# A change to a kernel

A Trainium2 kernel in raw Bass. Each change is traced through the code before it is run; then its result is given, and at the end why.

## The inputs

From the reference program:

~~~python
D_MODEL = 1024
BATCH = 1
SEQ = 256
DEPTH = 1
CHUNK = 64
N_META = 16
BLOCK = math.gcd(N_META, CHUNK)
N_MIXERS = 2
N_LAYERS_A = (DEPTH + N_MIXERS - 1) // N_MIXERS
N_LAYERS_B = DEPTH // N_MIXERS
EPS = 1e-6
D_FF = 2816
A_HEADS = 8
A_DK = D_MODEL // 2 // A_HEADS
A_DV = D_MODEL // A_HEADS
A_CONV = 4
A_QK = A_HEADS * A_DK
A_V = A_HEADS * A_DV
A_COLS = 2 * A_QK + 2 * A_V + 2 * A_HEADS
B_HEADS = 8
B_DK = 128
B_DV = D_MODEL // B_HEADS
B_F = B_HEADS * B_DK
B_I = B_HEADS * B_DV
B_COLS = 2 * B_F + 2 * B_I
DEPTH_2 = 2
HEAD_DIM = 64
N_ATT_HEADS = 8
ATT_WIDTH = N_ATT_HEADS * HEAD_DIM
N_CONV_GROUPS = 8
CONV_WIDTH = 512
MIX_WIDTH = ATT_WIDTH + CONV_WIDTH
IN_COLS = 4 * ATT_WIDTH + 4 * CONV_WIDTH
CONV_K = 3
DILATED_CONFIGS = ((128, 1), (512, 4), (2048, 16))
NUM_BUCKETS = 32
MAX_DISTANCE = 1024
Q_BLOCK = 128
_drawn_inputs = setup_inputs
def setup_inputs(seed=0):
    out = dict(first_inputs(seed))
    for name, value in second_inputs(seed + 1).items():
        if name != "x":
            out[name + "_2"] = value
    return out
def setup_inputs(seed=0):
    import zlib
    import numpy as np
    out = dict(_drawn_inputs(seed))
    spreads = {}
    factors = {'a_conv_b': 3.932, 'rel_bias_2': 3.425, 'post_norm_g_2': 4.11}
    for name, (base, spread) in spreads.items():
        noise = np.random.default_rng([zlib.crc32(name.encode()), seed]).standard_normal(out[name].shape)
        drawn = base * np.exp(spread * noise) if base else spread * noise
        out[name] = __import__('jax').numpy.asarray(drawn.astype(out[name].dtype))
    for name, factor in factors.items():
        out[name] = (out[name] * factor).astype(out[name].dtype)
    return out
~~~

## The kernel

This version passes the check below. Parts that the changes do not touch are left out, as marked.

~~~python
from contextlib import ExitStack
from functools import partial
import numpy as np
import concourse.bass as bass
from concourse import mybir
F32 = mybir.dt.float32
F32R = mybir.dt.float32r
ALU = mybir.AluOpType
ACT = mybir.ActivationFunctionType
AX_X = mybir.AxisListType.X
P = 128
D = 1024
KT = D // P
S = 256
NMETA = 16
T = S + NMETA
DFF = 2816
NF = DFF // P
NH = 8
EPS = 1e-6
NEG = -1.0e30
CH = 1024
NB_FFN = 2 * NF + NF
NB_A = 25 + 8
NB_L = 40
NCHUNK = 2 * NB_FFN + NB_A + 2 * NB_L
NADA = 48
V_NG = 0
V_CW = V_NG + 48
V_CB = V_CW + 32
V_BADA = V_CB + 8
V_PRE = V_BADA + 48
V_POST = V_PRE + 16
V_CW2 = V_POST + 16
V_C = V_CW2 + 24
V_GB = V_C + 8
NVEC = V_GB + 2
C_ID = 0
C_ONE = C_ID + 128
C_MASK = C_ONE + 128
C_E3 = C_MASK + 272
C_FOLD = C_E3 + 8
NCONST = C_FOLD + 128
def bucket_of(rel):
    n = np.abs(rel)
    nf = np.maximum(n, 1).astype(np.float32)
    large = 8 + (np.log(nf / np.float32(8)) / np.float32(np.log(1024 / 8)) * np.float32(8)).astype(np.int32)
    large = np.minimum(large, 15)
    return np.where(rel > 0, 16, 0) + np.where(n < 8, n, large)
def shape_constants():
# ... lines 51 to 57 left out
    c[:, C_FOLD:C_FOLD + 128] = np.tile(np.eye(32), (4, 4))
    rel = np.arange(-255, 256)
    mult = (np.abs(rel) <= 64).astype(np.float64) + (rel % 4 == 0) + (rel % 16 == 0)
# ... lines 61 to 64 left out
class Eng:
    def __init__(self, sem):
        self.sem, self.n, self.ops, self.seen = sem, 0, [], {}
    def wait(self, *marks):
        for m in marks:
            if m is not None and self.seen.get(id(m[0]), 0) < m[1]:
                self.seen[id(m[0])] = m[1]
                self.ops.append((None, m))
    def __call__(self, fn, *after):
        self.wait(*after)
        self.n += 1
        self.ops.append((fn, (self.sem, 1)))
        return (self.sem, self.n)
    def quiet(self, fn, *after):
        self.wait(*after)
        self.ops.append((fn, None))
    def dma(self, fn, mark, *after):
        self.wait(*after)
        self.ops.append((fn, (mark[0], 16)))
        return mark
    def replay(self, eng):
        for fn, m in self.ops:
            if fn is None:
                eng.wait_ge(m[0], m[1])
            elif m is None:
                fn()
            else:
                fn().then_inc(m[0], m[1])
def build(nc, xT, wst, wada, vec, cst, tab, rb, outT):
    ctx = ExitStack()
    with ctx:
        def sb(name, shape, dt=F32, c=ctx):
            return c.enter_context(nc.sbuf_tensor(name, shape, dt))
        def sem(name):
            return ctx.enter_context(nc.semaphore(name))
        NRAW, NW, NADR = 5, 5, 3
        raw = sb("raw", [P, NRAW, CH])
        w1 = sb("w1", [P, NW, CH], F32R)
        w2 = sb("w2", [P, NW, CH], F32R)
        hT = sb("hT", [P, KT, T])
        u1 = sb("u1", [P, KT, T], F32R)
        u2 = sb("u2", [P, KT, T], F32R)
        yg = sb("yg", [P, KT, T])
# ... lines 108 to 116 left out
        tmp = sb("tmp", [P, 4, T])
# ... lines 118 to 130 left out
        ps = ctx.enter_context(nc.psum_tensor("ps", [P, 8, 512], F32))
# ... lines 132 to 141 left out
        drt = nc.dram_tensor("bias_rows", [NH, 512], F32)
        m_x = []
        def load_x(q):
            m_x.extend(2 * [sp.dma(partial(nc.sync.dma_start, hT[:, 2 * q:2 * q + 2, :], xT[:, 2 * q:2 * q + 2, :]),
                                   (s_x[q], 16))])
        st = {"load": 0, "split": 0, "use": 0}
        used, split, freed, upper = {}, {}, {}, {}
        landed = {}
        def load():
            c = st["load"]
            st["load"] += 1
            m = (s_raw[c % NRAW], 16 * (c // NRAW + 1))
            landed[c] = sp.dma(partial(nc.sync.dma_start, raw[:, c % NRAW, :], wst[c]), m, freed.get(c - NRAW))
        def advance(upto):
            while st["split"] <= min(upto, NCHUNK - 1):
                c = st["split"]
                st["split"] += 1
                while st["load"] < min(c + NRAW, NCHUNK):
                    load()
                r, a, b = raw[:, c % NRAW, :], w1[:, c % NW, :], w2[:, c % NW, :]
                m = upper[c] = act(partial(nc.scalar.copy, a, r), landed[c], used.get(c - NW))
                split[c] = freed[c] = dve(partial(nc.vector.tensor_tensor, b, r, a.bitcast(F32), ALU.subtract),
                                          m, landed[c], used.get(c - NW))
        def chunk(ahead=NW - 1):
            c = st["use"]
            st["use"] += 1
            if ahead:
                advance(c + ahead)
            pe.wait(split[c])
            return c
        def done_chunk(c, mark):
            used[c] = mark
        free = {b: None for b in range(8)}
        rot = [0]
        def take():
            b = rot[0] % 4
            rot[0] += 1
            return b
        def tile_products(out, c, kt, x1, x2, first, last, mark):
            o = (kt % 8) * P
            a, b = w1[:, c % NW, o:o + P], w2[:, c % NW, o:o + P]
            pe.quiet(partial(nc.tensor.matmul, out, a, x1, start=first, stop=False))
            pe.quiet(partial(nc.tensor.matmul, out, a, x2, start=False, stop=False))
            f = partial(nc.tensor.matmul, out, b, x1, start=False, stop=last)
            return pe(f) if mark else pe.quiet(f)
        HB = 3
        ready = []
        def head(x1, x2, n, high, low, order=range(KT), hook=None, nb=HB):
            c_ = [chunk(0 if i else NW - 1) for i in range(nb)]
            b_ = [take() for _ in range(nb)]
            pe.wait(*[free[b] for b in b_])
            if high is um1:
                dense(6)
            order = list(order)
            for i, kt in enumerate(order[:KT - 1]):
# ... lines 197 to 200 left out
                for b, c in zip(b_, c_):
                    for w in (w1, w2):
                        pe.quiet(partial(nc.tensor.matmul, ps[:, b, 0:n], w[:, c % NW, o:o + P], x1[:, kt, :],
                                         start=i == 0 and w is w1, stop=False))
                pe.wait(low[kt])
                for b, c in zip(b_, c_):
# ... lines 207 to 212 left out
            for b, c in zip(b_, c_):
                m = tile_products(ps[:, b, 0:n], c, kt, x1[:, kt, :], x2[:, kt, :], False, True, True)
                done_chunk(c, m)
                ready.append((b, m))
        def block(x1, x2, n, mid=None, at=KT - 2, ahead=NW - 1):
            if ready:
# ... lines 219 to 222 left out
            for kt in range(KT):
                if mid and kt == at:
                    mid()
                m = tile_products(ps[:, b, 0:n], c, kt, x1[:, kt, :], x2[:, kt, :], kt == 0, kt == KT - 1,
# ... lines 227 to 229 left out
        def row_of_tiles(n_out, n_k, x1, x2, n, evac, after, paired=True):
# ... lines 231 to 237 left out
            for j in range(n_out):
                b = take()
                pe.wait(free[b])
                for kt in range(n_k):
                    if j == n_out - 1 and n == T and kt in (8, 12, 16):
                        first_boundary_sums(kt // 4 - 2)
                    elif j == n_out - 1 and n == S and kt == n_k // 2:
                        early_sums(n, paired)
                    pe.wait(after[kt] if j == 0 else None)
# ... lines 247 to 253 left out
                evac(j, b, m)
        ad = {"load": 0, "use": 0}
        sb_acc, sb_adr = {}, []
        ada_used, ada_land, acc_m = {}, {}, {}
        def ada_load():
            k = ad["load"]
            ad["load"] += 1
            adr = sb_adr[k // 24]
            ada_land[k] = sp.dma(partial(nc.sync.dma_start, adr[:, k % NADR, :], wada[k]),
                                 (s_ada[k % NADR], 16 * (k // NADR + 1)), ada_used.get(k - NADR))
        def ada_step(acc, guard=None):
            k = ad["use"]
            ad["use"] += 1
            kt, third = (k % 24) // 3, k % 3
            a, w, c = acc[:, 1024 * third:1024 * third + 1024], sb_adr[k // 24][:, k % NADR, :], cact[:, kt:kt + 1]
# ... lines 269 to 276 left out
        def ada_fold(third, acc, tr):
            a = slice(1024 * third, 1024 * third + 1024)
            m = dve(partial(nc.vector.transpose, tr[:, a], acc[:, a]), acc_m[third])
            part_m[third] = dve(partial(nc.vector.tensor_reduce, part[:, 32 * third:32 * third + 32],
                                        tr[:, a].rearrange("p (c f) -> p c f", f=32), AX_X, ALU.add),
                                m, part_m.get("used"))
        def ada_sums(l):
            pe.wait(free[4], m_fold, *[part_m[t] for t in range(3)])
            m = pe(partial(nc.tensor.matmul, ps[:, 4, 256:352], cs[:, C_FOLD:C_FOLD + 128], part[:, :], start=True,
                           stop=True))
            part_m["used"] = m
            for a in range(4):
                p = slice(32 * a, 32 * a + 32)
                mm = dve(partial(nc.vector.tensor_tensor, mod[p, 24 * l:24 * l + 24], ps[p, 4, 256 + a:352:4],
                                 vc[p, V_BADA + 24 * l:V_BADA + 24 * l + 24], ALU.add), m, m_vec)
            free[4] = mod_m[l] = mm
        def warm(count):
            pe.wait(free[4], m_cst)
            for _ in range(count):
                pe.quiet(partial(nc.tensor.matmul, ps[:, 4, 0:128], ones, ones, start=True, stop=True))
        def dense(count):
            pe.wait(free[4], m_dz)
            for _ in range(count):
                pe.quiet(partial(nc.tensor.matmul, ps[:, 4, 0:256], dz[:, 0:128], dz[:, :], start=True, stop=True))
        mod_m, part_m = {}, {}
        sqr, sgr, hyr = [None] * 4, [None] * 2, [None] * 2
        state = {"sqi": 0}
        def tok_tiles(n):
            return [(0, 128), (128, 256)] + ([(256, 272)] if n == T else [])
        def sum_tiles(n):
            return [(16, 144), (144, 272), (0, 16)] if n == T else [(0, 128), (128, 256)]
        SUM_Y, SUM_G, SUM_C = (0, 2, 4), (1, 3, 5), (0, 1, 2)
        def column_sums(bank, src, n, w, cols, first, last, *after):
            pe.wait(*after, free[bank] if first else None)
            tt = sum_tiles(n)
            nw = w[1] - w[0]
            for j, (a, e) in enumerate(tt):
                f = partial(nc.tensor.matmul, ps[0:e - a, bank, cols[j]:cols[j] + nw], src[:, a:e],
                            wts[:, w[0]:w[1]], start=(first and j == 0), stop=last, skip_group_check=True)
                m = pe(f) if j == len(tt) - 1 else pe.quiet(f)
            return m
        W_ONE, W_TWO = (0, 1), (1, 2)
        late = []
        def evac_tile(src, n, off, k, gain, gw, after, paired):
            i, i2 = state["sqi"] % 4, state["sqi"] % 2
            state["sqi"] += 1
            h, y = hT[:, k, off:off + n], yg[:, k, 0:n]
            to_yg = partial(nc.scalar.mul, y, src, gain)
            last = k == KT - 1
            pooled = not paired or gw
            if k == 0 and pooled:
                state["ya"] = act(partial(nc.scalar.activation, sqa[:, 0, 0:n], src, ACT.Square), after,
                                  state.get("early"))
                if paired:
                    state["ga"] = act(partial(nc.scalar.activation, sqa[:, 1, 0:n], src, ACT.Square, scale=gain))
            else:
                q = act(partial(nc.scalar.activation, sq[:, i, 0:n], src, ACT.Square), after, sqr[i])
            if not pooled:
                w = (W_MIX + 2 * k, W_MIX + 2 * k + 2)
                def row_sums():
                    sqr[i] = state["sum"] = column_sums(7, sq[:, i, :], n, w, SUM_Y, k == 0, last, q)
                if not last:
                    late.append(row_sums)
            elif 0 < k and not last:
                sqr[i] = state["ya"] = pool(partial(nc.gpsimd.tensor_tensor, sqa[:, 0, 0:n], sqa[:, 0, 0:n],
                                                    sq[:, i, 0:n], ALU.add), q, state["ya"])
                if paired:
                    q = act(partial(nc.scalar.activation, sqg[:, i2, 0:n], src, ACT.Square, scale=gain), sgr[i2])
                    sgr[i2] = state["ga"] = pool(partial(nc.gpsimd.tensor_tensor, sqa[:, 1, 0:n], sqa[:, 1, 0:n],
                                                         sqg[:, i2, 0:n], ALU.add), q, state["ga"])
            if not last:
                my = act(to_yg, after)
                if paired and k == 0:
                    state["ca"] = dve(partial(nc.vector.tensor_tensor, sqa[:, 2, 0:n], y, h, ALU.mult), my,
                                      state.get("early"))
                elif paired:
                    c = dve(partial(nc.vector.tensor_tensor, hyg[:, i2, 0:n], y, h, ALU.mult), my, hyr[i2])
                    hyr[i2] = state["ca"] = dve(partial(nc.vector.tensor_tensor, sqa[:, 2, 0:n], sqa[:, 2, 0:n],
                                                        hyg[:, i2, 0:n], ALU.add), c, state["ca"])
                return my
            c = None
            if not paired:
                warm(2)
                sqr[i] = state["sum"] = column_sums(7, sq[:, i, :], n, W_ONE, SUM_Y, False, True, q)
            else:
                if n == T:
                    dense(4)
                else:
                    state["early"] = column_sums(5, sqa[:, 2, :], n, W_TWO, SUM_C, True, False, state["ca"])
                if pooled:
                    sqr[i] = state["sum"] = column_sums(7, sq[:, i, :], n, gw, SUM_Y, False, True, q)
                else:
                    row_sums()
                c = dve(partial(nc.vector.scalar_tensor_tensor, hyg[:, i2, 0:n], src, gain, h, ALU.mult,
                                ALU.mult), q, hyr[i2])
                hyr[i2] = state["sum_c"] = column_sums(5, hyg[:, i2, :], n, W_TWO, SUM_C, False, True, c)
            return act(to_yg, after, c)
        def early_sums(n, paired):
            while late:
                late.pop(0)()
            if "ya" in state:
                column_sums(7, sqa[:, 0, :], n, W_ONE, SUM_Y, True, False, state.pop("ya"))
                state["early"] = (pe.sem, pe.n)
                if paired:
                    state["early"] = column_sums(7, sqa[:, 1, :], n, W_ONE, SUM_G, False, False, state["ga"])
        def first_boundary_sums(part):
            if part == 0:
                state["early"] = column_sums(7, sqa[:, 0, :], T, W_ONE, SUM_Y, True, False, state.pop("ya"))
            elif part == 1:
                state["early"] = column_sums(7, sqa[:, 1, :], T, W_ONE, SUM_G, False, False, state["ga"])
            else:
                state["early"] = column_sums(5, sqa[:, 2, :], T, W_TWO, SUM_C, True, False, state["ca"])
        def spread(bank, n, col, m):
            for j, (a, e) in enumerate(sum_tiles(n)):
                mm = pe(partial(nc.tensor.transpose, ps[:, bank, a:e], col[0:e - a, j:j + 1].broadcast_to([e - a, P]),
                                cs[0:e - a, C_ID:C_ID + e - a]), m, free[bank])
            return mm
        def rms_first(n, eps_of, fill=None):
            nt = len(sum_tiles(n))
            if eps_of is None:
                m = dve(partial(nc.vector.tensor_scalar, sst[:, 0:2], ps[:, 7, 0:4:2], EPS, None, ALU.add),
                        state["sum"], state.get("pow"))
            else:
                m = dve(partial(nc.vector.tensor_tensor, sst[:, 0:2], ps[:, 7, 0:4:2], eps_of[:, 0:2], ALU.add),
                        state["sum"], state.get("pow"))
                if nt == 3:
                    m = dve(partial(nc.vector.tensor_tensor, sst[0:16, 2:3], ps[0:16, 7, 4:5], eps_of[0:16, 2:3],
                                    ALU.add))
            m1 = state["pow"] = pool(partial(nc.gpsimd.tensor_tensor, rst[:, 0:nt], sst[:, 0:nt], eps3[:, 0:nt],
                                             ALU.pow), m, m_eps, state.get("bc"))
            mc = dve(partial(nc.vector.tensor_copy, sums[:, 0:4], ps[:, 7, 0:4]))
            if nt == 3:
                mc = dve(partial(nc.vector.tensor_copy, sums[0:16, 4:6], ps[0:16, 7, 4:6]))
            free[7] = mc
            mc = dve(partial(nc.vector.tensor_copy, sums[:, 6:8], ps[:, 5, 0:2]), state["sum_c"])
            if nt == 3:
                mc = dve(partial(nc.vector.tensor_copy, sums[0:16, 8:9], ps[0:16, 5, 2:3]))
            free[5] = mc
            if fill:
                fill(0)
                dense(1)
            else:
                dense(4)
            state["bc"] = r1 = spread(6, n, rst, m1)
            return r1, m1, mc
        def rms_second(n, m1, mc):
            nt = len(sum_tiles(n))
            rows = [P, P, 16]
            dve.wait(mc, m1)
            for j in range(nt):
                p = rows[j]
                g, c = SUM_G[j], 6 + SUM_C[j]
                mt = dve(partial(nc.vector.scalar_tensor_tensor, sst[0:p, j:j + 1], sums[0:p, g:g + 1],
                                 rst[0:p, j:j + 1], sums[0:p, c:c + 1], ALU.mult, ALU.add))
            dve.wait(mt)
            for j in range(nt):
                p = rows[j]
                mt = dve(partial(nc.vector.scalar_tensor_tensor, msh[0:p, j:j + 1], sst[0:p, j:j + 1],
                                 rst[0:p, j:j + 1], msh[0:p, j:j + 1], ALU.mult, ALU.add), state.get("pow2"))
            mt = dve(partial(nc.vector.tensor_scalar, msh[:, 0:nt], msh[:, 0:nt], EPS, None, ALU.max), mt)
            m2 = state["pow2"] = pool(partial(nc.gpsimd.tensor_tensor, rst2[:, 0:nt], msh[:, 0:nt], eps3[:, 0:nt],
                                              ALU.pow), mt, state.get("bc2"))
            return m2, mt
        def rms_pair(n, eps_of=None, fill=None):
            r1, m1, mc = rms_first(n, eps_of, fill)
            m2, _ = rms_second(n, m1, mc)
            if fill:
                fill(1)
                dense(3)
            else:
                dense(6)
            r2 = state["bc2"] = spread(5, n, rst2, m2)
            return r1, r2
        tmpr = [None] * 4
        ustate = {"use": None}
        um, um1 = {}, {}
        def normalise(n, off, gain, shift, r_mark, h_marks, extra=None, step=None, bank=6):
            out = []
            for k in range(KT):
                i = k % 4
                if step:
                    step(k)
                m = dve(partial(nc.vector.scalar_tensor_tensor,
                    tmp[:, i, 0:n], hT[:, k, off:off + n], gain(k), ps[:, bank, 0:n], ALU.mult, ALU.mult),
                    r_mark, h_marks[k], tmpr[i], extra)
                last = m
                if shift is None and k == 0:
                    a = dve(partial(nc.vector.scalar_tensor_tensor, u1[:, k, 0:n], hT[:, k, off:off + n], gain(k),
                                    ps[:, bank, 0:n], ALU.mult, ALU.mult), ustate["use"])
                elif shift is None:
                    a = act(partial(nc.scalar.copy, u1[:, k, 0:n], tmp[:, i, 0:n]), m, ustate["use"])
                elif k == 0:
                    a = dve(partial(nc.vector.tensor_scalar, u1[:, k, 0:n], tmp[:, i, 0:n], shift(k), None, ALU.add),
                            m, ustate["use"])
                else:
                    a = act(partial(nc.scalar.activation, u1[:, k, 0:n], tmp[:, i, 0:n], ACT.Identity,
                                                                  bias=shift(k)), m, ustate["use"])
                out.append((k, i, a, shift and shift(k)))
                um1[k] = a
                if k >= 1:
                    low(out, n)
            free[bank] = last
            low(out, n)
            return None
        def add_and_normalise(n, off, ygm, hm, gain, shift, extra=None, eps_of=None, fill=None):
            r1, r2 = rms_pair(n, eps_of, fill)
            mul, res = {}, {}
            def scaled(k):
                if k < KT:
                    mul[k] = dve(partial(nc.vector.tensor_tensor, yg[:, k, 0:n], yg[:, k, 0:n], ps[:, 6, 0:n],
                                         ALU.mult), r1, ygm[k])
                    if k == KT - 1:
                        free[6] = mul[k]
            def added(k):
                if k < KT:
                    eng, e = (dve, nc.vector) if k in (0, 4) else (pool, nc.gpsimd)
                    res[k] = eng(partial(e.tensor_tensor, hT[:, k, off:off + n], hT[:, k, off:off + n],
                                         yg[:, k, 0:n], ALU.add), mul[k], hm[k])
            def step(k):
                if k == 0:
                    scaled(0)
                    added(0)
                scaled(k + 1)
                added(k + 1)
            normalise(n, off, gain, shift, r2, res, extra, step, 5)
            return [res[k] for k in range(KT)]
        def add_and_weigh(n, off, ygm, hm, gain):
            r1, m1, mc = rms_first(n, None)
            mul, res, scale = {}, {}, {}
            def scaled(k):
                mul[k] = dve(partial(nc.vector.tensor_tensor, yg[:, k, 0:n], yg[:, k, 0:n], ps[:, 6, 0:n], ALU.mult),
                             r1, ygm[k])
                eng, e = (dve, nc.vector) if k in (0, 1, 4) else (pool, nc.gpsimd)
                res[k] = eng(partial(e.tensor_tensor, hT[:, k, off:off + n], hT[:, k, off:off + n], yg[:, k, 0:n],
                                     ALU.add), mul[k], hm[k])
            scaled(0)
            for k in range(KT):
                if k < KT - 1:
                    scaled(k + 1)
                h, u = hT[:, k, off:off + n], u1[:, k, 0:n]
                um1[k] = act(partial(nc.scalar.mul, u, h, gain(k)), res[k], ustate["use"])
                um[k] = dve(partial(nc.vector.scalar_tensor_tensor, u2[:, k, 0:n], h, gain(k), u.bitcast(F32),
                                    ALU.mult, ALU.subtract), um1[k])
                if k == 1:
                    scale["pow"], m = rms_second(n, m1, mc)
                    dve(partial(nc.vector.tensor_scalar, eps0[:, 0:2], msh[:, 0:2], EPS, None, ALU.mult), m)
            free[6] = mul[KT - 1]
            def spread_scale(i):
                if i == KT // 2:
                    m = state["bc2"] = spread(5, n, rst2, scale["pow"])
                    first["r"] = free[5] = dve(partial(nc.vector.tensor_copy, r0[:, 0:n], ps[:, 5, 0:n]), m)
            return [res[k] for k in range(KT)], spread_scale
        def low(out, n):
            k, i, a, s = out.pop(0)
            if s is None:
                m = dve(partial(nc.vector.tensor_tensor, u2[:, k, 0:n], tmp[:, i, 0:n],
                                                        u1[:, k, 0:n].bitcast(F32), ALU.subtract), a)
            else:
                m = dve(partial(nc.vector.scalar_tensor_tensor, u2[:, k, 0:n], tmp[:, i, 0:n], s,
                                                               u1[:, k, 0:n].bitcast(F32), ALU.add,
                                                               ALU.subtract), a)
            tmpr[i] = m
            um[k] = m
        first, r0 = {}, tmp[:, 2, :]
        def first_input(k):
            g = vc[:, V_NG + k:V_NG + k + 1]
            um1[k] = act(partial(nc.scalar.mul, u1[:, k, :], hT[:, k, :], g), m_x[k], m_vec)
            um[k] = dve(partial(nc.vector.scalar_tensor_tensor, u2[:, k, :], hT[:, k, :], g,
                                u1[:, k, :].bitcast(F32), ALU.mult, ALU.subtract), um1[k], m_x[k], m_vec)
        first_pooled = 5
        def first_square(k):
            i = k % 4
            if k == 0:
                first["acc"] = act(partial(nc.scalar.activation, sqa[:, 0, :], hT[:, 0, :], ACT.Square), m_x[0])
                return
            q = act(partial(nc.scalar.activation, sq[:, i, :], hT[:, k, :], ACT.Square), m_x[k], sqr[i])
            if k < first_pooled:
                sqr[i] = first["acc"] = pool(partial(nc.gpsimd.tensor_tensor, sqa[:, 0, :], sqa[:, 0, :],
                                                     sq[:, i, :], ALU.add), q, first["acc"])
            elif k == first_pooled:
                first["sq"] = q
            else:
                p = (k - 1) % 4
                first["sq"] = sqr[p] = dve(partial(nc.vector.tensor_tensor, sq[:, i, :], sq[:, p, :], sq[:, i, :],
                                                   ALU.add), q, first["sq"])
        def first_sums():
            i = (KT - 1) % 4
            state["early"] = column_sums(7, sqa[:, 0, :], T, W_ONE, SUM_Y, True, False, first["acc"], m_wts)
            m = sqr[i] = column_sums(7, sq[:, i, :], T, W_ONE, SUM_Y, False, True, first["sq"])
            m = dve(partial(nc.vector.tensor_scalar, sst[:, 0:2], ps[:, 7, 0:4:2], EPS, None, ALU.add), m)
            m = dve(partial(nc.vector.tensor_scalar, sst[0:16, 2:3], ps[0:16, 7, 4:5], EPS, None, ALU.add))
            free[7] = m
            dve.wait(m)
            dve(partial(nc.vector.tensor_copy, msh[:, 0:3], sst[:, 0:3]))
            dve(partial(nc.vector.tensor_scalar, eps0[:, 0:3], sst[:, 0:3], EPS, None, ALU.mult))
            first["pow"] = state["pow"] = pool(partial(nc.gpsimd.tensor_tensor, rst[:, 0:3], sst[:, 0:3],
                                                       eps3[:, 0:3], ALU.pow), m, m_eps)
        def first_spread():
            m = state["bc"] = spread(6, T, rst, first["pow"])
            first["r"] = free[6] = dve(partial(nc.vector.tensor_copy, r0, ps[:, 6, 0:T]), m)
        load()
        m_vec = sp.dma(partial(nc.sync.dma_start, vc[:, :], vec), (s_in[2], 16))
        for q in range(4):
            load_x(q)
        load()
        load()
        m_cst = sp.dma(partial(nc.sync.dma_start, cs[:, 0:C_MASK], cst[:, 0:C_MASK]), (s_in[0], 16))
        m_eps = pool(partial(nc.gpsimd.memset, eps3[:, :], -0.5))
        m_dz = dve(partial(nc.vector.tensor_copy, dz[:, :], eps3[:, 0:1].broadcast_to([P, 256])), m_eps)
        m_sst = pool(partial(nc.gpsimd.memset, sst[:, :], 1.0))
        pool(partial(nc.gpsimd.tensor_tensor, rst[:, :], sst[:, :], eps3[:, :], ALU.pow), m_sst, m_eps)
        dve.wait(m_sst)
        m_th = act(partial(nc.scalar.activation, tmp[:, 0, 0:8], vc[:, V_C:V_C + 8], ACT.Tanh, scale=0.5), m_vec)
        m_t = dve(partial(nc.vector.scalar_tensor_tensor, tmp[:, 1, 0:8], tmp[:, 0, 0:8], 1.0, vc[:, V_C:V_C + 8],
                                                         ALU.add, ALU.mult), m_th, m_vec)
        m_cact = dve(partial(nc.vector.tensor_scalar, cact[:, :], tmp[:, 1, 0:8], 0.5, None, ALU.mult), m_t)
        for i, g in enumerate((1, 5)):
            m_gh = dve(partial(nc.vector.tensor_scalar, gh[:, 8 * i:8 * i + 8],
                                                                vc[:, V_NG + 8 * g:V_NG + 8 * g + 8],
                                                                0.5, None, ALU.mult))
        tmpr[0] = tmpr[1] = m_cact
        dve(partial(nc.vector.memset, wts[:, :], 1.0 / D))
        m_wts = dve(partial(nc.vector.memset, wts[:, 1:2], 2.0 / D), (dve.sem, dve.n))
        W_MIX = 6
        def gain_weight(c, g, n=1):
            dve(partial(nc.vector.scalar_tensor_tensor, wts[:, c + 1:c + 2 * n:2], g, 1.0 / D, g, ALU.mult, ALU.mult),
                (dve.sem, dve.n))
            return (c, c + 2)
        w_ffn = [gain_weight(2, gh[:, 7:8]), gain_weight(4, gh[:, 15:16])]
        gain_weight(W_MIX, vc[:, V_NG + 24:V_NG + 32], KT)
        advance(0)
        for k in range(KT):
            first_input(k)
        advance(1)
        for k in range(4):
            first_square(k)
        advance(2)
        for k in range(4, KT):
            first_square(k)
        rbs = sb("rbs", [NH, 32])
        btf = Bt[:, :, :].rearrange("p k t -> p (k t)")
        tb, brow = btf[0:NH, 0:512], btf[0:NH, 512:1024]
        m_msk = sp.dma(partial(nc.sync.dma_start, cs[:, C_MASK:C_FOLD], cst[:, C_MASK:C_FOLD]), (s_msk, 16))
        m_fold = sp.dma(partial(nc.sync.dma_start, cs[:, C_FOLD:NCONST], cst[:, C_FOLD:NCONST]), (s_fold, 16))
        m_tb = sp.dma(partial(nc.sync.dma_start, tb, tab), (s_in[3], 16))
        m_rb = sp.dma(partial(nc.sync.dma_start, rbs[:, :], rb), (s_in[4], 16))
        bucket = bucket_of(np.arange(-255, 256))
        steps = [0] + [i for i in range(1, 511) if bucket[i] != bucket[i - 1]] + [512]
        def bias_rows():
            pool.wait(m_tb, m_rb)
            for a, e in zip(steps[:-1], steps[1:]):
                j = int(bucket[a])
                m = pool(partial(nc.gpsimd.tensor_scalar, brow[:, a:e], tb[:, a:e], rbs[:, j:j + 1], None, ALU.add))
            dst = bass.AP(tensor=drt, offset=0, ap=[[512, NH], [1, 512]])
            br_m["d"] = sp.dma(partial(nc.sync.dma_start, dst, brow), (s_in[5], 16), m)
        def bias_tile(h, w):
            src = bass.AP(tensor=drt, offset=512 * h, ap=[[1, P], [1, 384]])
            return sp.dma(partial(nc.sync.dma_start, Bt[:, h, :], src), (s_in[5], 32 + 16 * h), w)
        br_m = {}
        def first_blocks(x1, x2):
            out = []
            def f(w, c, kt, x, **kw):
                return partial(nc.tensor.matmul, ps[:, b, 0:T], w[:, c % NW, kt * P:kt * P + P], x[:, kt, :], **kw)
            for c in range(2):
                st["use"] += 1
                b = take()
                if c:
                    advance(NW - 1)
                pe.wait(free[b], upper[c])
                for kt in range(KT):
                    pe.quiet(f(w1, c, kt, x1, start=kt == 0, stop=False), um1[kt])
                    if not c:
                        dense(1)
                for last in range(2):
                    if last == c:
                        pe.wait(split[c])
                    for kt in range(KT):
                        e = last == 1 and kt == KT - 1
                        if last == c:
                            g = f(w2, c, kt, x1, start=False, stop=e)
# ... lines 657 to 660 left out
                done_chunk(c, m)
                out.append((b, m))
            def sums():
                pe.wait(m_cst)
                first_sums()
            out.append(block(x1, x2, T, sums, ahead=2))
            out.append(block(x1, x2, T, first_spread, KT - 4, 3))
            return out
        def ffn(n, gh_of, guard, hm, off, gw, hook=None):
            fx = ExitStack()
            h1 = sb(f"h1_{n}", [P, NF, n], F32R, fx)
            h2 = sb(f"h2_{n}", [P, NF, n], F32R, fx)
            sb_acc[n] = sb(f"acc_{n}", [P, 3072], F32, fx)
            sb_adr.append(sb(f"adr_{n}", [P, NADR, CH], F32, fx))
            hf = sb(f"hf_{n}", [P, 2, n], F32, fx)
            si = sb(f"si_{n}", [P, 2, n], F32, fx)
            fx.close()
            x1, x2 = u1[:, :, 0:n], u2[:, :, 0:n]
            pend = []
            hfr, sir, early = [None, None], [None, None], []
# ... lines 681 to 688 left out
            def finish():
                j, m = pend.pop(0)
                i = j % 2
                a = act(partial(nc.scalar.copy, h1[:, j, :], hf[:, i, :]), m)
                hmk[j] = hfr[i] = dve(partial(nc.vector.tensor_tensor, h2[:, j, :], hf[:, i, :],
                                                                 h1[:, j, :].bitcast(F32), ALU.subtract), a)
# ... lines 695 to 699 left out
            for j in range(NF):
                i = j % 2
                if (j % 3 and (n == T or j > 2)) or (n == S and j in (3, 6)):
                    ada_step(acc)
                if n == T and j == 8:
                    bias_rows()
                bg, mg = early.pop(0) if early else block(x1, x2, n)
                bu, mu = early.pop(0) if early else block(x1, x2, n)
                z = free[bg] = dve(partial(nc.vector.tensor_tensor, zg[:, i, 0:n], ps[:, bg, 0:n], r0[:, 0:n],
                                           ALU.mult), mg, first["r"], sir[i])
                if n == S and j < 2:
                    advance(st["use"] + 1 + j)
                s = sir[i] = act(partial(nc.scalar.activation, si[:, i, :], zg[:, i, 0:n], ACT.Silu), z, hfr[i])
                m = free[bu] = dve(partial(nc.vector.tensor_tensor, hf[:, i, :], si[:, i, :], ps[:, bu, 0:n],
                                                                   ALU.mult), s, mu, hfr[i])
                pend.append((j, m))
                if len(pend) > 1:
                    finish()
            ustate["use"] = mu
            finish()
            act.wait(m_gh)
            def evac(j, b, mk):
                while j < 4 and 0 < ad["use"] % 24 < (17, 20, 22, 24)[j]:
                    ada_step(acc)
                if 3 <= j < 6:
                    ada_fold(j - 3, acc, sb_adr[-1].rearrange("p a c -> p (a c)"))
                if j == 6:
                    ada_sums(0 if n == T else 1)
                free[b] = ygm[j] = evac_tile(ps[:, b, 0:n], n, off, j, gh_of(j), gw, mk, True)
            ygm = {}
            row_of_tiles(KT, NF, h1, h2, n, evac, hmk)
            return ygm
        def vg(i):
            return lambda k: vc[:, V_NG + 8 * i + k:V_NG + 8 * i + k + 1]
# ... lines 734 to 743 left out
        SW = sb("SW", [P, 4, 640], F32, ax)
# ... lines 745 to 760 left out
        dve.wait(pe_done)
        x1, x2 = u1[:, :, :], u2[:, :, :]
        mz = dve(partial(nc.vector.memset, zp[:, :, 0:3], 0.0))
        act.wait((dve.sem, dve.n))
# ... lines 765 to 794 left out
        def log_gates(stage):
            if stage == 0:
                m = dve(partial(nc.vector.tensor_scalar, fx_, fx_, vc[0:8, V_GB + 1:V_GB + 2], None, ALU.add), m_f0)
                gm["ab"] = act(partial(nc.scalar.activation, t1, fx_, ACT.Abs), m)
            elif stage == 1:
                m = act(partial(nc.scalar.activation, t2, t1, ACT.Exp, scale=-1.0), gm["ab"])
                gm["l"] = act(partial(nc.scalar.activation, t1, t2, ACT.Ln, bias=cs[0:8, C_ONE:C_ONE + 1]), m)
            elif stage == 2:
                m = dve(partial(nc.vector.scalar_tensor_tensor, t2, fx_, 0.0, t1, ALU.min, ALU.subtract), gm["l"])
                m_on = dve(partial(nc.vector.memset, on, 1.0))
# ... lines 805 to 820 left out
        for j in range(8):
# ... lines 822 to 835 left out
            qkm[j] = cvr[i] = act(partial(nc.scalar.activation, qk[:, j, :], cv[:, i, :], ACT.Silu,
                                          bias=vc[:, V_CB + j:V_CB + j + 1]), c)
            pend_v.append((j, mv))
            br_m["w"] = bias_tile(j, br_m["d"])
        m_a, m_nM = gm["a"], gm["nM"]
        ogm = {}
        def gate_block(h):
            b, m = block(x1[:, :, 16:T], x2[:, :, 16:T], S)
            ogm[h] = free[b] = act(partial(nc.scalar.activation, og[:, h, :], ps[:, b, 0:S], ACT.Tanh, scale=0.5), m)
# ... lines 845 to 857 left out
        COL = [(0, 0, 0, 256, 128), (368, 368, 112, 256, 128), (256, 624, 240, 256, 16)]
# ... lines 859 to 908 left out
        def output(h):
# ... lines 910 to 916 left out
            a = act(partial(nc.scalar.copy, y1[:, h, :], og[:, h, :]), m)
            pend_y.append((h, a))
            yw1[h] = a
            if len(pend_y) > 1:
                low_y()
        def low_y():
            h, a = pend_y.pop(0)
            yw[h] = dve(partial(nc.vector.tensor_tensor, y2[:, h, :], og[:, h, :], y1[:, h, :].bitcast(F32),
                                ALU.subtract), a)
# ... lines 926 to 930 left out
        for h in range(NH):
# ... lines 932 to 935 left out
            sums_over_keys(h)
            if h % 2 == 0 and h < NH - 2:
                weights(h // 2 + 1)
        output(NH - 3)
        ustate["use"] = swr[3]
        ygm = {}
        def last_outputs(i):
            if i in (2, 4):
                output(5 + i // 2)
            elif i == 5:
                low_y()
        def evac_mix(gain, ygm, paired=True):
            def evac(j, b, mk_):
                free[b] = ygm[j] = evac_tile(ps[:, b, 0:S], S, 16, j, gain(j), None, mk_, paired)
            return evac
        row_of_tiles(KT, KT, y1, y2, S, evac_mix(vg(3), ygm), (yw1, yw, range(KT), last_outputs))
# ... lines 952 to 954 left out
        def layer_gains(l):
            dve.wait(mod_m[l])
            m_G = dve(partial(nc.vector.scalar_tensor_tensor,
                G2[:, l, :], mod[:, 24 * l + 8:24 * l + 16], 1.0, vc[:, V_PRE + 8 * l:V_PRE + 8 * l + 8],
                ALU.add, ALU.mult))
            m_G = dve(partial(nc.vector.tensor_tensor,
                GP2[:, l, :], mod[:, 24 * l + 16:24 * l + 24], vc[:, V_POST + 8 * l:V_POST + 8 * l + 8], ALU.mult))
            if l == 0:
                gain_weight(W_MIX, GP2[:, l, :], KT)
            return m_G
# ... lines 965 to 967 left out
        def gain_rows(half):
            b = take()
            pe.wait(m_G[1], free[b])
            for j in range(4):
                k = 4 * half + j
                m = pe(partial(nc.tensor.transpose, ps[:, b, 128 * j:128 * j + 128],
                               GP2[:, 1, k:k + 1].broadcast_to([P, P]), ident))
            last["g"] = free[b] = act(partial(nc.scalar.copy, grow[:, 512 * half:512 * half + 512], ps[:, b, :]), m)
        def token_outputs(m1, m2, mx1, mx, hm):
            order = (0, 1, 2, 4, 5, 6, 3, 7)
            bank = [[take(), take()] for _ in range(2)]
            done = {}
            def products(i, c, t):
                kt = order[i]
                pe.wait(mx1[kt], mx[kt])
                x, y = m1[:, kt, 128 * t:128 * t + 128], m2[:, kt, 128 * t:128 * t + 128]
                for hf in range(2):
                    a, b = w1[:, c % NW, 512 * hf:512 * hf + 512], w2[:, c % NW, 512 * hf:512 * hf + 512]
                    out = ps[:, bank[t][hf], :]
                    pe.quiet(partial(nc.tensor.matmul, out, x, a, start=i == 0, stop=False))
                    pe.quiet(partial(nc.tensor.matmul, out, x, b, start=False, stop=False))
                    done[t, hf] = pe(partial(nc.tensor.matmul, out, y, a, start=False, stop=i == KT - 1))
                return done[t, 1]
            def rows_of_h(t):
                for k in range(KT):
                    b = 4 + 2 * t + k // 4
                    if k % 4 == 0:
                        pe.wait(free[b], m_cst)
                    last["h", t] = pe(partial(nc.tensor.transpose, ps[:, b, 128 * (k % 4):128 * (k % 4) + 128],
                                              hT[:, k, 16 + 128 * t:144 + 128 * t], ident), hm[k])
            st4 = sums[:, 0:4]
            def finish(t):
                gy = [ygf[:, 1024 * t + 512 * hf:1024 * t + 512 * hf + 512] for hf in range(2)]
                q = []
                for hf in range(2):
                    q.append(act(partial(nc.scalar.activation, gy[hf], ps[:, bank[t][hf], :], ACT.Square, scale=1.0 / 32,
                                         accum_out=st4[:, 2 * t + hf:2 * t + hf + 1]), done[t, hf]))
                def weighed(hf):
                    return dve(partial(nc.vector.tensor_tensor, gy[hf], ps[:, bank[t][hf], :],
                                       grow[:, 512 * hf:512 * hf + 512], ALU.mult), q[hf], last["g"])
                weighed(0)
# ... lines 1009 to 1020 left out
                return m
            pe.wait(*[free[b] for b2 in bank for b in b2])
            early = KT - NW
            for i in range(early):
# ... lines 1025 to 1028 left out
            for i in range(early, KT):
                cc.append(chunk())
                products(i, cc[-1], 0)
            rows_of_h(0)
# ... lines 1033 to 1037 left out
        def layer(l, ygm, hm):
# ... lines 1039 to 1049 left out
            PT = sb(f"PT{l}", [P, 2, 2, S], F32, lx)
# ... lines 1051 to 1062 left out
            dve.wait((act.sem, act.n))
            x1, x2 = u1[:, :, 0:S], u2[:, :, 0:S]
            qm, ex, nrm, ptm, mx, mx1 = {}, {}, {}, {}, {}, {}
            head(x1, x2, S, um1, um, nb=4)
            for j in range(8):
# ... lines 1068 to 1070 left out
                if j < 2:
                    advance(st["use"] + 1 + j)
            pe.wait(free[5], free[6])
            for c4 in range(4):
                c = chunk()
                for kk in range(2):
                    kt = 2 * c4 + kk
                    a, bw = w1[:, c % NW, 512 * kk:512 * kk + 512], w2[:, c % NW, 512 * kk:512 * kk + 512]
                    for tt in range(2):
                        for n_, (xx, ww) in enumerate(((x1, a), (x1, bw), (x2, a))):
                            f = (partial(nc.tensor.matmul,
                                ps[:, 5 + tt, :], xx[:, kt, 128 * tt:128 * tt + 128], ww,
                                start=kt == 0 and n_ == 0, stop=kt == 7 and n_ == 2))
                            end = tt == 1 and n_ == 2 and kk == 1
                            m = pe(f) if end else pe.quiet(f)
                done_chunk(c, m)
# ... lines 1087 to 1090 left out
            def silu2(dst, b, m, w, wr=None):
                a = act(partial(nc.scalar.activation, w, ps[:, b, 0:S], ACT.Tanh, scale=0.5), m, wr)
                q = free[b] = dve(partial(nc.vector.scalar_tensor_tensor, dst, w, 1.0, ps[:, b, 0:S], ALU.add,
                                                                         ALU.mult), a)
                return q
# ... lines 1096 to 1116 left out
            def weights2(k):
                for h in (2 * k, 2 * k + 1):
                    i = h % 4
                    r_ = dve(partial(nc.vector.reciprocal, st_[:, i, 4:6], st_[:, i, 2:4]), ex[h])
                    for t in range(2):
                        nrm[h] = pool(partial(nc.gpsimd.tensor_scalar, Sb[:, i, t, :], Sb[:, i, t, :],
                                              st_[:, i, 4 + t:5 + t], None, ALU.mult), r_)
            def transposes(h):
                i = h % 4
                pe.wait(free[5], nrm[h])
                for j in range(2):
                    for t in range(2):
                        mt = pe(partial(nc.tensor.transpose,
                            ps[:, 5, S * j + 128 * t:S * j + 128 * t + 128], Sb[:, i, t, 128 * j:128 * j + 128],
                            ident))
                sbr[i] = mt
                ptm[h] = free[5] = act(partial(nc.scalar.copy, PT[:, h % 2, :, :],
                                                          ps[:, 5, :].rearrange("p (j q) -> p j q", q=S)),
                                   mt, ptr[h % 2])
            def values(k):
                pe.wait(ptm[2 * k], ptm[2 * k + 1], mV, free[6])
                for j in range(2):
                    for e in range(2):
                        h, hp = 2 * k + e, 64 * e
                        mo = pe(partial(nc.tensor.matmul, ps[hp:hp + 64, 6, 0:S], Vt[:, j, 64 * h:64 * h + 64],
                                        PT[:, e, j, :], start=j == 0, stop=j == 1, skip_group_check=True))
                ptr[0] = ptr[1] = mo
                dve.wait(mx.get(k - 2))
                m = free[6] = dve(partial(nc.vector.scalar_tensor_tensor,
                    at[:, k % 2, :], sg[:, k, :], 0.5, ps[:, 6, S - 1::-1], ALU.mult, ALU.mult), mo, sgm[k])
                todo.append(partial(split_mix, k, at[:, k % 2, :], m))
            def split_mix(k, src, m):
                a = act(partial(nc.scalar.copy, m1[:, k, :], src), m)
                mx1[k] = a
                mx[k] = pool(partial(nc.gpsimd.tensor_tensor, m2[:, k, :], src, m1[:, k, :].bitcast(F32),
                                     ALU.subtract), a)
                return mx[k]
# ... lines 1154 to 1157 left out
            def split_conv(j, m):
                cm["x"] = split_mix(4 + j, cw_[:, 2, :], m)
            wr = None
            for at_ in range(21):
                k, part = at_ // 4, at_ % 4
                if part in (0, 1) and 0 < k < 5:
                    transposes(2 * k - 2 + part)
                if part == 0 and k < 4:
                    scores(k)
                if part == 1 and k < 4:
                    weights2(k)
                if part == 3 and 0 < k:
                    values(k - 1)
                while todo:
# ... lines 1172 to 1182 left out
                if part == 0:
                    cm["u"] = free[b] = act(partial(nc.scalar.copy, cw_[:, 0, :], ps[:, b, 0:S]), m, cm.get("cu"))
                elif part == 1:
                    cm["cu"] = free[b] = dve(partial(nc.vector.tensor_tensor, cu[:, 1:S + 1], cw_[:, 0, :],
                                                     ps[:, b, 0:S], ALU.mult), m, cm["u"], cm.get("t"))
# ... lines 1188 to 1191 left out
                    cm["t"] = dve(partial(nc.vector.scalar_tensor_tensor, cw_[:, 1, :], cu[:, 2:S + 2], cwt(2),
                                          cw_[:, 1, :], ALU.mult, ALU.add), m)
                elif part == 2:
                    cm["b"] = free[b] = dve(partial(nc.vector.scalar_tensor_tensor, cw_[:, 2, :], cw_[:, 1, :], 0.5,
                                                    ps[:, b, 0:S], ALU.mult, ALU.mult), m, cm["t"], cm.get("x"))
                else:
# ... lines 1198 to 1201 left out
                    cm["x"] = None
                    todo.append(partial(split_conv, j, m))
            ustate["use"] = (pe.sem, pe.n)
            if l == 1:
                return None, token_outputs(m1, m2, mx1, mx, hm)
# ... lines 1207 to 1215 left out
            def _(e):
                sp.replay(e)
            @blk.tensor
            def _(e):
                pe.replay(e)
            @blk.vector
            def _(e):
                dve.replay(e)
            @blk.scalar
            def _(e):
                act.replay(e)
            @blk.gpsimd
            def _(e):
                pool.replay(e)
def kernel(x, meta_tokens, norm_gains, ffn_w_in, ffn_w_out, a_w_in, a_conv_w, a_conv_b, a_gate_b, a_w_out,
# ... lines 1231 to 1234 left out
    A = np.asarray
    def cols(w):
        w = A(w)
        n = w.shape[1] // P
        return w.reshape(KT, P, n, P).transpose(2, 1, 0, 3).reshape(n, P, CH)
    def tiles(w):
        w = A(w)
        k = w.shape[0] // P
        t = w.reshape(k, P, KT, P).transpose(2, 0, 1, 3).reshape(k * KT // 8, 8, P, P)
        return t.transpose(0, 2, 1, 3).reshape(-1, P, CH)
    def ffn_chunks(i):
        g = cols(A(ffn_w_in)[0, i])
        gu = np.stack([g[:NF], g[NF:]], 1).reshape(2 * NF, P, CH)
        return [gu, tiles(A(ffn_w_out)[0, i])]
# ... lines 1249 to 1256 left out
    for l in range(2):
        w = A(w_in_2)[l]
        parts.append(cols(w[:, 0:1024]))
        parts.append(w[:, 1024:1536].reshape(4, 2, P, 512).transpose(0, 2, 1, 3).reshape(4, P, CH))
        parts.append(cols(w[:, 1536:2048]))
        q = cols(w[:, 2048:4096]).reshape(4, 4, P, CH)
        parts.append(np.stack([q[0], q[2], q[1], q[3]], 1).reshape(16, P, CH))
        if l == 0:
            parts.append(tiles(A(w_out_2)[l]))
        else:
            parts.append(A(w_out_2)[l].reshape(KT, P, D)[[0, 1, 2, 4, 5, 6, 3, 7]])
    wst = np.ascontiguousarray(np.concatenate(parts, 0))
    wada = np.ascontiguousarray(A(w_ada_2).reshape(2 * KT, P, 3, CH).transpose(0, 2, 1, 3).reshape(NADA, P, CH))
    def col(v):
        v = A(v)
        return v.reshape(-1, P).T
# ... lines 1273 to 1283 left out
    aps = [nc.dram_tensor(k, list(v.shape), F32, kind="ExternalInput").ap() for k, v in arrays.items()]
    out = nc.dram_tensor("outT", [S, D], F32, kind="ExternalOutput").ap()
# ... lines 1286 to 1289 left out
~~~

## The check

Each version is built for the chip and then run in the instruction-level simulator with its race detector on. The run must end, and the outputs must be finite and agree with the reference within bounds. A version can fail by a data race, a semaphore race, a deadlock, NaN or inf, wrong values, a read of memory that it has not written, or a refusal by the build. The simulator fills memory that was never written with NaN and refuses most reads of bytes that still belong to an earlier tile.

## Change 1, to the kernel above

~~~diff
--- before.py
+++ after.py
@@ -456,22 +456,22 @@
                 i = k % 4
                 if step:
                     step(k)
+                if shift is None and k == 0:
+                    a = dve(partial(nc.vector.scalar_tensor_tensor, u1[:, k, 0:n], hT[:, k, off:off + n], gain(k),
+                                    ps[:, bank, 0:n], ALU.mult, ALU.mult), r_mark, h_marks[k], ustate["use"])
                 m = dve(partial(nc.vector.scalar_tensor_tensor,
                     tmp[:, i, 0:n], hT[:, k, off:off + n], gain(k), ps[:, bank, 0:n], ALU.mult, ALU.mult),
                     r_mark, h_marks[k], tmpr[i], extra)
                 last = m
-                if shift is None and k == 0:
-                    a = dve(partial(nc.vector.scalar_tensor_tensor, u1[:, k, 0:n], hT[:, k, off:off + n], gain(k),
-                                    ps[:, bank, 0:n], ALU.mult, ALU.mult), ustate["use"])
-                elif shift is None:
+                if shift is None and k:
                     a = act(partial(nc.scalar.copy, u1[:, k, 0:n], tmp[:, i, 0:n]), m, ustate["use"])
-                elif k == 0:
+                elif shift and k == 0:
                     a = dve(partial(nc.vector.tensor_scalar, u1[:, k, 0:n], tmp[:, i, 0:n], shift(k), None, ALU.add),
                             m, ustate["use"])
-                else:
+                elif shift:
                     a = act(partial(nc.scalar.activation, u1[:, k, 0:n], tmp[:, i, 0:n], ACT.Identity,
                                                                   bias=shift(k)), m, ustate["use"])
-                out.append((k, i, a, shift and shift(k)))
+                out.append((k, i, m if k == 0 and not shift else a, shift and shift(k)))
                 um1[k] = a
                 if k >= 1:
                     low(out, n)
~~~

### Trace

1. The diff, in order.
   - In `normalise`, when `shift is None and k == 0`, the direct write of `u1[:, 0, 0:n]` moves ahead of the `tmp` product. It now waits on `r_mark, h_marks[k], ustate["use"]`.
   - The old copy of that instruction after `m` is removed. It waited on `ustate["use"]` only, behind the waits of `m`.
   - The branches become `shift is None and k`, `shift and k == 0` and `shift`.
   - The tuple for `low` carries `m` instead of `a` for k = 0 without shift.
   - Touched: `u1`, `tmp`, PSUM bank `bank` (5 from `add_and_normalise`), and the DVE semaphore order.

2. Branch coverage. With shift None, k = 0 takes the first `if` and no later one, and k = 1..7 takes `if shift is None and k`. With a callable shift, which is truthy, k = 0 takes the DVE `tensor_scalar` and k = 1..7 the ACT activation. `a` is therefore assigned on every trip, and no trip reuses a stale `a`. The shifted path emits the same instructions as before.

3. Order at k = 0, shift None. `step(0)` issues `scaled(0)`, `added(0)`, `scaled(1)`, `added(1)`. `added(0)` runs on DVE because k is in (0, 4), and returns `res[0]`. Say the DVE count then stands at N. The new `a` gets N+1 and `m` gets N+2; formerly `m` had N+1 and `a` N+2.

4. Does `a` read finished operands? It reads `hT[:, 0]`, `gain(0)` and `ps[:, 5, 0:n]`. `h_marks[0]` is `res[0]`, so the same-engine read after write is closed by a semaphore wait. `r_mark` is the last `spread(5, n, rst2, m2)` transpose on PE. That PE engine completes matmuls in program order, so its last mark covers all three tiles at n = 272. The first reader of bank 5 carries the wait itself.

5. Lost waits: the old `a` sat behind `tmpr[i]` and `extra` too. `tmpr[0]` guards the `tmp[:, 0]` slot, which `a` no longer precedes with a write and never touches; `m` still waits on it. What does `extra` guard? The calls of `add_and_normalise` are in omitted lines, so its value is not visible. On the printed lines, `a` reads `hT`, bank 5 and the gain. The shiftless gain form `vg(i)` reads `vc`, and DVE waited on `m_vec` at the beginning. Gains computed into `G2` come from `layer_gains`, and the printed modulation pairs belong to the two later layers. No printed line makes a shiftless call depend on `extra`.

6. Can `a` overwrite `u1` while PE reads it? It waits on `ustate["use"]`. After the first `ffn` this is `mu`, the mark of the last input block. The old instruction had the same guard, so that write after read is covered.

7. Could the earlier wait on `use` block DVE for ever? `mu` is a PE mark queued before `row_of_tiles`, the column sums and the spread whose mark is `r_mark`. DVE already waits on the later PE mark, so the `mu` wait is satisfied by then. No cycle appears.

8. Is the mark in `low` sufficient? At k = 1, `low` pops (0, 0, m, None) and reads `tmp[:, 0]` and `u1[:, 0]`. Both writers are DVE. The wait is DVE semaphore ≥ N+2, and that value needs the increments of both `a` (N+1) and `m` (N+2). Using `a` here would have left `tmp` unguarded; `m` is the later mark. In the tuple, `not shift` with k = 0 picks exactly this case. `tmpr[0]` and `um[0]` then follow from the `low` result.

9. PE side. `um1[0]` is now N+1 and covers the write of `u1[:, 0]`, the only data a `w @ x1[:, 0]` product needs. Did a PE wait on it formerly guard something of `m`? Bank 5 is guarded by `free[bank] = last`, with `last` the `m` of k = 7, issued after every read of the bank. `u2` is guarded by `low[kt]`. `tmp` is never read by PE.

10. Middle and last trips. At k = 4, slot i = 0: `m` waits on `tmpr[0]`, set by the `low` call at k = 1 for entry 0. At k = 7, `low` pops 6 inside the loop and 7 after it. For these the tuple holds the ACT mark `a`, which itself waited on `m`, so `tmp` and `u1` are both complete.

11. Legality. The moved instruction has unchanged operands: one SBUF tensor, one PSUM tensor, a [P, 1] scalar, and an F32R output in SBUF. The Trainium skill page on PSUM allows VectorE one PSUM tensor input, and there is only one. Adjacent `a` and `m` both read bank 5 on one engine and write different buffers. Space is unchanged.

12. Weighing. The values are identical: the same product goes to `u1`, and the residual is `tmp − u1`. The riskiest new access is the early write of `u1[:, 0]`, closed by `r_mark, h_marks[k], ustate["use"]`; the swapped mark is closed by `m` having the higher DVE count. The remaining doubt is the unseen `extra`. The forecast is a pass.

Verdict before the run: it passes the check (chance of passing: 95 in 100).

### Result

The version passed the check. It also gave the right result on a Trainium2 chip.

## Why change 1 passed

A near version failed with a data race:

~~~text
RaceCondition: Single-core race (core 0)
READ(tmp) without proper synchronization with prior op WRITE(tmp) which is DVE instruction #227, but this READ is only synchronized with DVE instructions through #226.
Prior Instruction I-7905 : DVE TensorScalarPtr out=[dt.float32@tmp_set:[[1088, 128], [1, 272]]] in=[dt.float32@hT_set:[[2176, 128], [1, 272]], dt.float32@vc_set+16:[[202, 128], [1, 1]], dt.float32@ps_set+2560:[[4096, 128], [1, 272]]] op0=AluOpType.mult reverse0=False op1=AluOpType.mult reverse1=False apply_transpose=False is_tensor_scalar_addr=False is_scalar_tensor_tensor=True is_tensor_tensor_scan=False negate_second_output=False  update:S[s_dve]++1
[cut]
~~~

From that version to this one:

~~~diff
--- before.py
+++ after.py
@@ -472,5 +472,5 @@
                     a = act(partial(nc.scalar.activation, u1[:, k, 0:n], tmp[:, i, 0:n], ACT.Identity,
                                                                   bias=shift(k)), m, ustate["use"])
-                out.append((k, i, a, shift and shift(k)))
+                out.append((k, i, m if k == 0 and not shift else a, shift and shift(k)))
                 um1[k] = a
                 if k >= 1:
~~~

For k = 0 without shift, the change issues the `u1` product (`a`) before the `tmp` product (`m`), so on DVE `m` now has the higher semaphore count. `low` subtracts `u1` from `tmp[:, i, 0:n]` and waits only on the mark stored in `out`. What keeps this right is `out.append((k, i, m if k == 0 and not shift else a, ...))`: one DVE count, `m`, covers both writes.

The near version stored `a`. Its message says the read of `tmp` is synchronized through DVE #226, while the write of `tmp` is #227. The prior instruction writes slot 0 of `tmp` with 272 columns, from `hT`, `vc_set+16` and `ps_set+2560`, which is 5 × 512, bank 5. That is `m` at k = 0. The reader is not named; it is likely the `tensor_tensor` subtract in `low`.

The deciding rule comes from the message and the Trainium skill's VectorE page alike: program order on DVE does not make a same-engine read after write safe; a semaphore wait on the later writer does. Before the change `a` came second, so its mark covered both.

The trace in hindsight. The forecast was right. Step 8 decided it: DVE ≥ N+2 needs both increments, and "Using `a` here would have left `tmp` unguarded" is what the near version's run shows, with #226 and #227 in the places of N+1 and N+2. Step 5 rested on left-out call lines for `extra`; the pass closes that doubt for the simulator, and `vc_set+16` confirms that the gain of this call comes from `vc`, at offset 16, gain row 2.

To carry over. When two same-engine writes are swapped and a later reader waits on one stored mark, check that the stored mark belongs to whichever write is now issued last. Recheck as well the waits the moved instruction used to inherit from the one before it.
